# A change to a kernel

A Trainium2 kernel in Tile. Each change is traced through the code before it is run; then its result is given, and at the end why.

## The inputs

From the reference program:

~~~python
D_MODEL = 1024
BATCH = 1
SEQ = 512
DEPTH = 2
DEC_BATCH = 8
DEC_SEQ = 1
PAST_LEN = 512
PAGE_SIZE = 128
N_MIXERS = 2
N_NSA = (DEPTH + 1) // 2
N_SSD = DEPTH // 2
D_FF = 4 * D_MODEL
EPS = 1e-6
NSA_HEADS = 16
NSA_HEAD_DIM = D_MODEL // NSA_HEADS
NSA_KV_HEADS = 4
NSA_REP = NSA_HEADS // NSA_KV_HEADS
NSA_KV_W = 2 * NSA_KV_HEADS * NSA_HEAD_DIM
NSA_IN = NSA_HEADS * NSA_HEAD_DIM + 3 * NSA_KV_W + 3 * NSA_HEADS
CMP_BLOCK = 32
CMP_STRIDE = 16
SEL_BLOCK = 64
SEL_TOPK = 8
WINDOW = 512
Q_BLOCK = 128
SSD_D_INNER = 2 * D_MODEL
SSD_HEAD_DIM = 64
SSD_HEADS = SSD_D_INNER // SSD_HEAD_DIM
SSD_GROUPS = 4
SSD_REP = SSD_HEADS // SSD_GROUPS
SSD_STATE = 128
SSD_CONV_W = 4
SSD_CHUNK = 256
SSD_CONV_DIM = SSD_D_INNER + 2 * SSD_GROUPS * SSD_STATE
SSD_IN = SSD_D_INNER + SSD_CONV_DIM + SSD_HEADS
BIG = 1e30
NEG = -1e30
kernel_name = 'nsa_ssd_hybrid_step'
~~~

The reference program's inputs, by name, type and shape:

~~~text
x_prompt: float32 [1, 512, 1024]
x_sample: float32 [8, 1, 1024]
cache_kv_cmp: float32 [1, 40, 128, 2, 4, 64]
cache_kv_sel: float32 [1, 40, 128, 2, 4, 64]
cache_kv_win: float32 [1, 8, 512, 2, 4, 64]
state_ssm: float32 [1, 8, 32, 64, 128]
state_conv: float32 [1, 8, 3, 3072]
page_table: int32 [8, 4]
c_prompt: float32 [1, 1024]
c_sample: float32 [8, 1024]
ada_w: float32 [2, 1024, 6144]
ada_b: float32 [2, 6144]
norm_w: float32 [2, 2, 1024]
mlp_w1: float32 [2, 1024, 4096]
mlp_w2: float32 [2, 4096, 1024]
nsa_w_in: float32 [1, 1024, 2608]
nsa_w_out: float32 [1, 1024, 1024]
nsa_cmp_pe: float32 [1, 2, 32, 64]
nsa_cmp_w1: float32 [1, 2, 2048, 64]
nsa_cmp_w2: float32 [1, 2, 64, 64]
ssd_w_in: float32 [1, 1024, 5152]
ssd_conv_w: float32 [1, 4, 3072]
ssd_conv_b: float32 [1, 3072]
ssd_dt_bias: float32 [1, 32]
ssd_a_log: float32 [1, 32]
ssd_d: float32 [1, 32]
ssd_norm_w: float32 [1, 2048]
ssd_w_out: float32 [1, 2048, 1024]
final_norm_w: float32 [1024]
~~~

## The kernel

This version passes the check below. Parts that the changes do not touch are left out, as marked.

~~~python
import contextlib
import numpy as np
import concourse.bacc as bacc
import concourse.bass as bass
import concourse.tile as tile
from concourse import mybir
from concourse.bass_utils import run_bass_kernel_spmd
F32 = mybir.dt.float32
F32R = mybir.dt.float32r
I32 = mybir.dt.int32
AF = mybir.ActivationFunctionType
ALU = mybir.AluOpType
AX = mybir.AxisListType
PSUM = bass.MemoryType.PSUM
D = 1024
NB = 8
T = 520
HF = 260
NEG = -1e30
CONST_COLS = [('ident', 128), ('tri', 128), ('e2', 32), ('negq', 128), ('negs', 128), ('selb', 256),
              ('cadd', 128), ('cmul', 128), ('gsum', 128), ('gsel', 16), ('gmask', 4), ('sel2', 16), ('jc', 6)]
CONST_AT = {}
_o = 0
for _n, _w in CONST_COLS:
    CONST_AT[_n] = (_o, _w)
    _o += _w
NCONST = _o
def shape_constants():
    c = np.zeros((128, NCONST), np.float32)
    def put(name, a):
        o, w = CONST_AT[name]
        c[:a.shape[0], o:o + w] = a
    i = np.arange(128)
    put('ident', np.eye(128, dtype=np.float32))
    put('negq', np.where(i[None, :] <= i[:, None], 0.0, NEG))
    put('tri', (i[:, None] <= i[None, :]).astype(np.float32))
    put('negs', np.where(i[:, None] <= i[None, :], 0.0, NEG))
    t = np.arange(4)[None, :, None] * 128 + i[:, None, None]
    ok = (16 * np.arange(32)[None, None, :] + 31 <= t) & (np.arange(32) < 31)
    put('cadd', np.where(ok, 0.0, NEG).reshape(128, 128))
    put('cmul', ok.astype(np.float32).reshape(128, 128))
    j, hc = i // 32, i % 32
    gp, r, e = hc // 8, (hc // 2) % 4, hc % 2
    live = hc < 16
    g = 2 * gp + e
    b = np.arange(8)
    put('selb', np.stack([(b[:, None] == 4 * k + j[None, :]) & live[None, :] for k in range(2)], 1)
        .astype(np.float32).reshape(8, 256))
    put('gsel', ((np.arange(16)[None, :] == (g * 4 + r)[:, None]) & live[:, None]).astype(np.float32))
    put('gmask', ((np.arange(4)[None, :] == g[:, None]) & live[:, None]).astype(np.float32))
    put('gsum', ((j[:, None] == j[None, :]) & (g[:, None] == g[None, :]) & live[:, None] & live[None, :]).astype(np.float32))
    put('sel2', (((j[:, None, None] == np.arange(4)[None, None, :]) & (r[:, None, None] == np.arange(4)[None, :, None])
                  & live[:, None, None]).astype(np.float32)).reshape(128, 16))
    put('e2', (i[:, None] % 32 == np.arange(32)[None, :]).astype(np.float32))
    put('jc', np.broadcast_to(np.arange(1, 7, dtype=np.float32), (128, 6)))
    return c
def cols_of(p, s):
    return np.concatenate([p[:, :256], s[:, :4], p[:, 256:], s[:, 4:]], axis=1)
def chunks(w, kt, nc):
    n = w.shape[1] // nc
    return np.ascontiguousarray(w.reshape(kt, 128, n, nc).transpose(2, 1, 0, 3)).reshape(n, 128, kt * nc)
def head_order():
    return [(2 * gp + e) * 4 + r for gp in range(2) for r in range(4) for e in range(2)]
# ... lines 64 to 108 left out
    def by_group(v, ax):
        t = np.split(v, 24, ax)
        return np.stack([t[k] for g in range(4) for k in (16 + g, 20 + g, 4 * g, 4 * g + 1, 4 * g + 2, 4 * g + 3)], 0)
# ... lines 112 to 122 left out
OUTS = {
# ... lines 124 to 132 left out
    def uncol(a):
        a = a.reshape(a.shape[:-1] + (2, HF))
        p = np.concatenate([a[..., 0, :256], a[..., 1, :256]], -1)
        s = np.concatenate([a[..., 0, 256:], a[..., 1, 256:]], -1)
        return p, s
# ... lines 138 to 152 left out
    def ungroup(a):
        t = [None] * 24
        for g in range(4):
            for n, k in enumerate((16 + g, 20 + g, 4 * g, 4 * g + 1, 4 * g + 2, 4 * g + 3)):
                t[k] = np.moveaxis(a[:, g * 6 + n], 0, -1)
        return np.concatenate(t, -1)
    out.append(ungroup(o['cv_p'])[None, None])
    out.append(ungroup(o['cv_s'])[:, 1:][None])
    return tuple(np.ascontiguousarray(v) for v in out)
NW = 4
NH = 6
U1 = [128, T]
def halves(ap):
    return ap.rearrange("p (h n) -> p h n", h=2)
BOTH = slice(0, 2)
def prompt(ap, hs=BOTH):
    return halves(ap)[:, hs, 0:256]
def sample(ap, hs=BOTH):
    return halves(ap)[:, hs, 256:260]
def tok(c):
    return (c // 2) * HF + (c % 2) * 128
def ck(c):
    return slice(c * 128, (c + 1) * 128)
def run_all(gen):
    for _ in gen:
        pass
class Weaver:
    def __init__(self, gens):
        self.gens = list(gens)
        self.credit = 0.0
    def step(self, n=1.0):
        self.credit += n
        while self.credit >= 1.0 and self.gens:
            self.credit -= 1.0
            try:
                next(self.gens[0])
            except StopIteration:
                self.gens.pop(0)
                self.credit += 1.0
    def finish(self):
        while self.gens:
            run_all(self.gens.pop(0))
class Step:
    def __init__(self, nc, tc, ins, outs):
        self.nc, self.tc, self.I, self.O = nc, tc, ins, outs
        self.n = 0
        self.tags = {}
    @contextlib.contextmanager
    def phase(self, name, tags, space=None):
        kw = {} if space is None else {'space': space}
        with self.tc.tile_pool(name=name, bufs=1, **kw) as pool:
            old = {t: self.tags.get(t) for t in tags}
            for t, b in tags.items():
                if not isinstance(b, str):
                    self.tags[t] = (pool, b, t)
            for t, b in tags.items():
                if isinstance(b, str):
                    self.tags[t] = self.tags[b]
            yield pool
            self.tags.update(old)
    def nm(self, s):
        self.n += 1
        return f"{s}{self.n}"
    def tile(self, tag, shape, dt=F32):
        pool, b, tag = self.tags[tag]
        return pool.tile(list(shape), dt, name=self.nm(tag), tag=tag, bufs=b)
    def U(self, tag, dt=F32):
        return self.tile(tag, U1, dt)
    def const(self, shape, dt=F32, pool=None, name='c'):
        n = self.nm(name)
        return (pool or self.pc).tile(list(shape), dt, name=n, tag=n)
    def small(self, shape, name, bufs=4):
        return self.pc.tile(list(shape), F32, name=self.nm(name), tag=name, bufs=bufs)
    def A(self):
        return self.tile('a', [128, 2, 512])
    def C(self, name):
        o, w = CONST_AT[name]
        for first, t in self.cts:
            if first <= o < first + t.shape[1]:
                return t[:, o - first:o - first + w]
        raise KeyError(name)
    def load_consts(self, t, a, b, q=None):
        o = CONST_AT[a][0]
        e = sum(CONST_AT[b])
        (q or self.load)(t[:, 0:e - o], self.I['const'][:, o:e])
        self.cts.append((o, t[:, 0:e - o]))
    def mm(self, out, lhsT, rhs, start, stop):
        self.nc.tensor.matmul(out, lhsT, rhs, start=start, stop=stop, skip_group_check=True)
    def tr(self, out, in_):
        k = in_.shape[0]
        self.nc.tensor.transpose(out, in_, self.C('ident')[0:k, 0:k])
    def copy(self, out, in_, **kw):
        self.nc.scalar.activation(out, in_, AF.Copy, **kw)
    def act(self, out, in_, f, **kw):
        self.nc.scalar.activation(out, in_, f, **kw)
    def tt(self, out, a, b, op):
        self.nc.vector.tensor_tensor(out, a, b, op=op)
    def ts(self, out, a, s1, s2=None, op0=ALU.mult, op1=None):
        if op1 is None:
            self.nc.vector.tensor_scalar(out, a, s1, None, op0=op0)
        else:
            self.nc.vector.tensor_scalar(out, a, s1, s2, op0=op0, op1=op1)
    def stt(self, out, a, s, b, op0, op1, **kw):
        self.nc.vector.scalar_tensor_tensor(out, a, s, b, op0=op0, op1=op1, **kw)
    def vcopy(self, out, in_):
        self.nc.vector.tensor_copy(out, in_)
    def load(self, out, in_):
        self.nc.sync.dma_start(out, in_)
    def aux(self, out, in_):
        self.nc.gpsimd.dma_start(out, in_)
    def store(self, out, in_):
        self.nc.gpsimd.dma_start(out, in_)
    def load_to(self, n):
        while self.loaded < min(n, len(self.plan)):
            key = self.plan[self.loaded]
            t = self.tile('w', [128, 1024])
            src = self.source(key)
            if callable(src):
                src(t)
            else:
                self.load(t, src)
            self.raw[key] = t
            self.loaded += 1
    def source(self, key):
        I = self.I
        kind, *n = key
        if kind == 'ada':
            return I['ada_w'][n[0], n[1], n[2]]
        if kind == 'w2':
            return I['w2'][n[0], n[1], n[2]]
        if kind == 'w1':
            return I['w1'][n[0], n[1]]
        if kind == 'selk':
            return lambda t: self.pages(t, 'selk', n[0], self.nc.sync)
        return I[kind][n[0]]
    def pages(self, t, name, b, eng):
        v = t.rearrange("p (g c) -> p g c", g=4)
        n = self.pt[0:1, b * 4:b * 4 + 4]
        if name != 'cmp':
            n = t[0:1, 0:4].bitcast(I32)
            self.nc.gpsimd.tensor_copy(n, self.pt[0:1, b * 4:b * 4 + 4])
        rs = [eng.value_load(n[:, g:g + 1], min_val=0, max_val=self.I[name].shape[0] - 1) for g in range(4)]
        for g, r in enumerate(rs):
            eng.dma_start(v[:, g, :], self.I[name][bass.ds(r, 1)].rearrange("a p c -> p (a c)"))
    def get_raw(self, key):
        assert key in self.where, key
        self.load_to(self.where[key] + NW)
        return self.raw.pop(key)
    def split(self, key):
        if key in self.hl:
            return
        r = self.get_raw(key)
        hi = self.tile('wh', [128, 1024], F32R)
        lo = self.tile('wh', [128, 1024], F32R)
        self.copy(hi, r)
        self.tt(lo, r, hi, ALU.subtract)
        self.hl[key] = (hi, lo)
    def ahead(self, key, n=2):
        k = self.order.index(key)
        for x in self.order[k:k + n + 1]:
            if x == 'stop':
                break
            if x not in self.done:
                self.split(x)
                self.done.add(x)
    def weights(self, key):
        self.ahead(key)
        return self.hl.pop(key)
    def unit(self, ps, w, nk, c0, m, rhs, ks=None, hs=(0, 1)):
        hi, lo = w
        hi = hi.rearrange("p (k c) -> p k c", k=nk)
        lo = lo.rearrange("p (k c) -> p k c", k=nk)
        ks = list(range(nk)) if ks is None else ks
        for k in ks:
            xh, xl = rhs[k]
            for n, (ww, xx) in enumerate(((hi, xh), (hi, xl), (lo, xh))):
                for h in hs:
                    self.mm(ps[:m, h, 0:HF], ww[:, k, c0:c0 + m], xx[:, h * HF:(h + 1) * HF],
                            k == 0 and n == 0, k == nk - 1 and n == 2)
            yield
    def product(self, key, h):
        w = self.weights(key)
        ps = self.A()
        run_all(self.unit(ps, w, 8, 0, 128, h))
        return ps
    def first_products(self, keys, h):
        ws = [self.weights(k) for k in keys]
        ps = [self.A() for _ in keys]
        for k in range(8):
            for p, w in zip(ps, ws):
                run_all(self.unit(p, w, 8, 0, 128, h, [k]))
        return ps
    def load_ada(self, l, cg, whole=False):
        ws = []
        if whole:
            for kq in range(4):
                t = self.tile('wh', [128, 1024])
# ... lines 350 to 352 left out
        for kt in range(8):
            t = self.tile('h', [128, 512])
# ... lines 355 to 357 left out
    def ada(self, l, cg, tag='f', ws=None, fine=False):
        ps = self.tile(tag, [128, 512])
# ... lines 360 to 370 left out
        s = self.tile('ad', [128, 512])
        self.copy(s, ps)
        yield
        p = self.tile(tag, [128, 4, 4, 32])
# ... lines 375 to 383 left out
    def norm_to(self, l=None, which=0):
        self.l, self.which = l, which
        if (l, which) != (0, 0):
            self.norm_a()
        self.us = self.small([128, 8, 2, 4], 'us', 1)
        self.xa = []
    def norm_a(self):
        l, which = self.l, self.which
        o = 24 * which
        self.s = self.m[l][:, o:o + 8, :]
        self.a = self.small([128, 8, 9], 'A', 1)
        w = self.nw[:, 2 * l + which, :]
        self.stt(self.a, self.m[l][:, o + 8:o + 16, :], 1.0, w[:, :, None].to_broadcast([128, 8, 9]), ALU.add, ALU.mult)
# ... lines 397 to 413 left out
    def scaled(self, k):
        x = self.X[:, k, :]
        xa = self.U('h' if k < 7 else 'x7')
        self.copy(xa, x, scale=self.a[:, k, 0:1])
        self.tt(self.us[:, k], sample(x), halves(self.a[:, k, 1:9]), ALU.mult)
        self.xa.append(xa)
    def rnorm(self, parts, n, tags, scale=1.0, hs=(0, 1)):
        p = self.tile(tags[0], [128, 512])
# ... lines 422 to 431 left out
        b = self.tile(tags[1], [128, 512])
# ... lines 433 to 439 left out
    def norm(self, tags=('n', 'r'), fill=None):
        r = self.rnorm(self.parts, D, tags)
        next(r)
        if fill:
            next(fill)
        self.r = next(r)
    def boundary(self, tags, cg, ftag):
        ada = self.ada(1, cg, ftag, fine=True)
        for _ in range(8):
            next(ada)
        self.norm(tags, fill=ada)
        next(ada)
        h = self.modulated(lambda: next(ada))
        run_all(ada)
        return h
    def modulated(self, hook=None):
# ... lines 456 to 458 left out
        for k in range(8):
# ... lines 460 to 464 left out
            hi, lo = self.U('h', F32R), self.U('h', F32R)
            self.act(prompt(hi), prompt(x), AF.Identity, bias=s[:, k, 0:1])
            self.copy(sample(hi), self.us[:, k])
            self.stt(prompt(lo), prompt(x), s[:, k, 0:1], prompt(hi), ALU.add, ALU.subtract)
            self.tt(sample(lo), self.us[:, k], sample(hi), ALU.subtract)
            out.append((hi, lo))
# ... lines 471 to 474 left out
    def residual(self, l, gate, k, ps, hs=BOTH):
        g = self.m[l][:, gate * 8 + k, :]
        x = self.X[:, k, :]
        t = self.small([128, 2, 4], 't8')[:, hs]
        self.tt(t, ps[:, hs, 256:260], halves(g[:, 1:9])[:, hs], ALU.mult)
        self.tt(sample(x, hs), sample(x, hs), t, ALU.add)
        self.stt(prompt(x, hs), ps[:, hs, 0:256], g[:, 0:1], prompt(x, hs), ALU.mult, ALU.add)
    def setup(self):
        nc = self.nc
        I = self.I
        self.pt = self.const([1, 32], I32)
        self.load(self.pt, I['pt'])
        self.cts = []
        self.load_consts(self.const([128, 288]), 'ident', 'e2')
        self.cw1 = [self.U('kv') for _ in range(4)]
        for n in range(4):
            self.load(self.cw1[n][:, 0:512], I['cw1'][:, n * 512:(n + 1) * 512])
        self.cmp_raw = {}
        self.cpe = self.const([128, 2, 2, 8], pool=self.pn)
        self.aux(self.cpe.rearrange("p a b c -> p (a b c)"), I['cpe'])
        self.cw2 = self.const([64, 2, 64], pool=self.pn)
        self.aux(self.cw2.rearrange("p a b -> p (a b)"), I['cw2'])
        cin = self.tile('s', [128, 8, 32])
        self.aux(cin.rearrange("p a b -> p (a b)"), I['c'])
        self.adab = self.const([128, 2, 48])
        self.aux(self.adab, I['ada_b'])
        self.nw = self.const([128, 5, 8])
        self.aux(self.nw, I['norm_w'])
        self.X = self.const([128, 8, T])
        self.ones = self.const([128, 128])
        nc.vector.memset(self.ones, 1.0)
        self.eps = self.const([128, 1])
        nc.vector.memset(self.eps, 1e-6)
        self.identR = self.const([128, 128], F32R)
        self.vcopy(self.identR, self.C('ident'))
        self.m = [self.const([128, 48, 9]) for _ in range(2)]
        self.sc = self.const([128, 8, 32])
        th = self.tile('s', [128, 256])
        f = "p a b -> p (a b)"
        self.act(th, cin.rearrange(f), AF.Tanh, scale=0.5)
        self.stt(self.sc.rearrange(f), th, 1.0, cin.rearrange(f), ALU.add, ALU.mult)
        self.ts(self.sc.rearrange(f), self.sc.rearrange(f), 0.5)
    def setup_late(self):
        I = self.I
        wg = self.tile('s', [128, 384])
        self.aux(wg, I['w_gate'])
        self.wg = [self.tile('kv', [128, 384], F32R) for _ in range(2)]
        self.copy(self.wg[0], wg)
        self.tt(self.wg[1], wg, self.wg[0], ALU.subtract)
        t = self.tile('s', [128, 256])
        self.aux(t[:, 0:128], I['const'][:, CONST_AT['negq'][0]:CONST_AT['negq'][0] + 128])
        self.aux(t[:, 128:256], I['const'][:, CONST_AT['negs'][0]:CONST_AT['negs'][0] + 128])
        self.negqR = self.const([128, 128], F32R, self.pn)
        self.vcopy(self.negqR, t[:, 0:128])
        self.negsR = self.const([128, 128], F32R)
        self.vcopy(self.negsR, t[:, 128:256])
        u = self.U('np')
        self.load_consts(u[:, 0:256], 'selb', 'selb', self.aux)
        self.gt = u[:, 256:448].rearrange("p (a b) -> p a b", a=4)
        self.load_consts(self.U('np'), 'cadd', 'jc', self.aux)
    def w1at(self, kv, pp, lo, hi):
        t = self.cw1[kv * 2 + pp // 4]
        return t[:, (pp % 4) * 128 + lo:(pp % 4) * 128 + hi]
    def cmp_bias(self):
        ps = self.tile('t', [64, 2])
        for kv in range(2):
            for n in range(16):
                half, pp = divmod(n, 8)
                self.mm(ps[:, kv:kv + 1], self.w1at(kv, pp, 64 * half, 64 * half + 64),
                        self.cpe[:, kv, half, pp:pp + 1], n == 0, n == 15)
        self.cb = self.const([64, 2], pool=self.pn)
        self.vcopy(self.cb, ps)
        self.w2dup = self.const([64, 2, 64], pool=self.pn)
        for n in range(2):
            self.vcopy(self.w2dup[:, n], self.cw2[:, 0])
    def cmp_hidden(self, ps, kv, n, tag):
        r = "p (a c) -> p a c"
        bs = self.tile('s', [64, 512])[:, 0:n * 32].rearrange(r, c=32)
        src = ps[:, kv, 0:n * 32].rearrange(r, c=32)
        self.act(bs, src[64:128], AF.Identity, bias=self.cb[:, kv:kv + 1])
        pre = self.tile('s', [64, 512])[:, 0:n * 32].rearrange(r, c=32)
        self.nc.gpsimd.memset(pre[:, :, 31:32], 0.0)
        self.tt(pre[:, :, 0:31], src[0:64, :, 0:31], bs[:, :, 1:32], ALU.add)
        th = self.tile(tag, [64, 512])[:, 0:n * 32]
        self.act(th, pre.rearrange("p a c -> p (a c)"), AF.Tanh, scale=0.5)
        self.stt(th, th, 1.0, pre.rearrange("p a c -> p (a c)"), ALU.add, ALU.mult)
        return th
    def load_cmp(self, b, q):
        t = self.tile('cm', [128, 2048])
        self.pages(t, 'cmp', b, q)
        self.cmp_raw[b] = t
    def cmp_sample(self):
        self.KCs = self.U('np')[:, 0:512].rearrange("p (b g c) -> p b g c", b=8, g=2)
        self.tv, th = [], []
        def keys(k):
            pk = self.tile('t', [128, 512])
            self.mm(pk, self.w2dup.rearrange("p a b -> p (a b)"), th[k], True, True)
            for e in range(2):
                src = pk[64 * e:64 * e + 64].rearrange("p (b gp e c) -> p b gp e c", b=4, gp=2, e=2)[:, :, :, e, :]
                self.act(self.KCs[64 * e:64 * e + 64, 4 * k:4 * k + 4], src, AF.Copy, scale=0.5)
        for k in range(2):
            ps = self.A()
# ... lines 577 to 591 left out
    def cmp_values(self, k):
        out = []
        for n in range(2):
            pv = self.tile('f', [32, 512])
            for q in range(8):
                c = n * 8 + q
                self.mm(pv[:, q * 64:(q + 1) * 64], self.tv[k][:, c * 32:(c + 1) * 32], self.cw2[:, 1], True, True)
            v = self.tile('s', [32, 512])
            self.act(v, pv, AF.Copy, scale=0.5)
            out += [v[:, 0:256], v[:, 256:512]]
        return out
    def gates_fin(self, ps):
# ... lines 604 to 607 left out
        p = self.tile('t', [128, 512])
# ... lines 609 to 617 left out
        p = self.tile('t', [128, 2, 3, 16])
        for k in range(2):
            self.mm(p[:, k].rearrange("p r h -> p h r"), self.C('selb')[0:8, k * 128:(k + 1) * 128], gs, True, True)
        t = self.tile('s', [128, 2, 3, 16])
# ... lines 622 to 624 left out
    def q_fin(self, i, ps):
        qa, qb = self.U('q', F32R), self.U('q', F32R)
        va = qa[:, 0:512].rearrange("p (h n) -> p h n", h=2)
        vb = qb[:, 0:512].rearrange("p (h n) -> p h n", h=2)
        s = ps[:, :, 0:256]
        self.copy(va[0:64], s[0:64])
        self.copy(vb[64:128], s[64:128])
        self.tt(va[64:128], s[0:64], va[0:64], ALU.subtract)
        self.tt(vb[0:64], s[64:128], vb[64:128], ALU.subtract)
        self.vcopy(halves(self.qs[:, i, :]), ps[:, :, 256:260])
        self.Q[i] = (qa, qb)
    def qblk_fin(self):
        for e in range(2):
            r = slice(64 * e, 64 * e + 64)
            for gp in range(2):
                o = self.qblk[r, :, gp, gp * 8 + e:gp * 8 + 8:2]
                self.vcopy(o, self.qs[r, gp * 4:gp * 4 + 4, :].rearrange("p r b -> p b r"))
    def kv_raw(self, br, n, ps):
        f = self.U('s')
        self.copy(halves(f), ps[:, :, 0:HF])
        self.store(self.O['kv'][br, n], f)
        return f
# ... lines 647 to 659 left out
    def cmp_prompt(self):
        ps = self.A()
# ... lines 662 to 671 left out
        pk = self.tile('t', [128, 128])
        self.mm(pk, self.w2dup.rearrange("p a b -> p (a b)"), th, True, True)
        pv = self.tile('t', [128, 256])
# ... lines 675 to 705 left out
    def v_fin(self, br, gp, ps):
# ... lines 707 to 709 left out
        p = self.tile('t', [128, 512])
        for t in range(4):
            self.tr(p[:, t * 128:(t + 1) * 128], f[:, tok(t):tok(t) + 128])
        p2 = self.tile('f', [8, 128])
# ... lines 714 to 718 left out
    def att_cmp(self, i):
        gp = i // 4
        s = self.tile('t', [128, 512])
# ... lines 722 to 726 left out
        p = self.tile('pcm', [128, 512])
        self.copy(p, s)
        yield
        s = self.tile('t', [128, 512])
# ... lines 731 to 742 left out
        self.act(p, p, AF.Exp, scale=0.125)
# ... lines 744 to 754 left out
        x = self.tile('t', [128, 512])
        for t in range(4):
            self.tr(x[:, ck(t)], p[:, t].rearrange("p h c -> p (h c)"))
        pt = self.tile('ptc', [128, 512])
# ... lines 759 to 762 left out
    def two(self, w):
        if w <= 256:
            t = self.U('h')
            return [t[:, 0:w], t[:, 256:256 + w]]
        return [self.U('h'), self.U('h')]
    def att_qk(self, n):
# ... lines 769 to 773 left out
        one = self.tile('sc', [128, 2, 256]) if w <= 256 else None
        self.S[n] = []
        for k in range(2):
            s = self.tile('sc', [128, 512]) if one is None else one[:, k]
# ... lines 778 to 799 left out
    def att_scale(self, n):
        i, t, e = n
        w = (t + 1) * 128
        p, z = self.P[n]
        self.nc.vector.reciprocal(z, z)
        h = (2 * (i // 4) + e) * 4 + i % 4
        self.tt(z, z, self.gt[:, t, 3 * h + 1:3 * h + 3], ALU.mult)
        for k in range(2):
            self.ts(p[k][:, 0:w], p[k][:, 0:w], z[:, k:k + 1])
    def att_tr(self, n, k):
        i, t, e = n
        w = (t + 1) * 128
        p, _ = self.P[n]
        x = self.tile('t', [128, 512])
        for j in range(t + 1):
            self.tr(x[:, j * 128:(j + 1) * 128], p[k][:, j * 128:(j + 1) * 128])
        if k == 0:
            self.PT[n] = self.two(w)
        self.copy(self.PT[n][k][:, 0:w], x[:, 0:w])
        if k:
            self.P.pop(n)
    def att_pv(self, i, t):
        gp = i // 4
        pts = [self.PT.pop((i, t, e)) for e in range(2)]
        if t == 0:
            self.Ops = self.tile('o', [128, 512])
# ... lines 826 to 841 left out
    def attention(self, fill, rate):
        items = [(i, t, e) for i in range(8) for t in range(4) for e in range(2)]
        N = len(items)
# ... lines 845 to 863 left out
    def sam_cmp(self):
        s = self.tile('f', [128, 512])
# ... lines 866 to 896 left out
        q = self.tile('f', [128, 512])
# ... lines 898 to 902 left out
        pt = self.tile('ptsc', [32, 256])
# ... lines 904 to 915 left out
        for k in range(2):
            vc = self.cmp_values(k)
            yield
            o = self.tile('f', [128, 256])
# ... lines 920 to 924 left out
    def load_values(self, name, b):
        t = self.tile('wh', [128, 1024])
        if name == 'selv':
            self.pages(t, name, b, self.nc.gpsimd)
        else:
            self.load(t, self.I['winv'][b])
            self.store(self.O['kwin'][1, b], t)
        return t
    def sam_branch(self, br, k, ada):
        sel = br == 1
        s = self.tile('f', [128, 512])
# ... lines 936 to 960 left out
        p = self.tile('s', [128, 512])
        z = self.small([128, 2], 'z2s')
        self.act(p, s, AF.Exp, scale=0.125, bias=m, accum_out=z[:, 0:1])
        pn = self.small([128, 1], 'pn')
        self.act(pn, sn, AF.Exp, scale=0.125, bias=m)
# ... lines 966 to 973 left out
        x = self.tile('f', [128, 512])
        for t in range(4):
            self.tr(x[:, t * 128:(t + 1) * 128], p[:, t * 128:(t + 1) * 128])
        pt = self.tile('s', [128, 512])
        self.copy(pt, x)
        x = self.tile('f', [128, 256])
# ... lines 980 to 983 left out
        o = self.tile('f', [128, 256])
# ... lines 985 to 992 left out
    def sam_fin(self):
# ... lines 994 to 996 left out
        p = self.tile('f', [128, 512])
        for n in range(4):
            self.tr(p[:, ck(n)], self.oacc[:, ck(n)])
        o = self.tile('s', [128, 512])
# ... lines 1001 to 1009 left out
    def sam_put(self):
        for i in range(8):
            hi, lo = self.oh[i]
            self.copy(sample(hi), self.osam[:, i])
            self.tt(sample(lo), self.osam[:, i], sample(hi), ALU.subtract)
    def nsa(self, h, cs):
# ... lines 1016 to 1022 left out
        self.vnew = self.tile('np', [8, 512]).rearrange("p (a b) -> p a b", a=2)
# ... lines 1024 to 1028 left out
        ps = self.A()
# ... lines 1030 to 1046 left out
    def attend(self):
        fill = [self.sam_cmp()]
        cgs = [(0, n) for n in range(4, 12)] + [(1, 0), (1, 1)]
        fill.append(self.ada(*cgs.pop(0)))
        for br, k in SAM_ORDER:
            fill.append(self.sam_branch(br, k, self.ada(*cgs.pop(0))))
        fill.append(self.sam_fin())
        fill += [self.ada(*c) for c in cgs]
        wv = Weaver(fill)
        self.attention(wv, ATT_RATE)
        wv.finish()
        self.sam_put()
    def nsa_out(self):
        h = [self.oh[i] for i in range(8)]
        self.norm_to(0, 1)
        for n in range(8):
            ps = self.product(('w_nout', n), h)
            self.residual(0, 2, n, ps)
            self.square(n)
            self.scaled(n)
        self.oh = {}
    def mlp(self, l, h, cgs, early=None):
        hid = {}
        def hidden_fin(b, n, ps):
            sq = self.U('t')
            self.act(halves(sq), ps[:, :, 0:HF], AF.Relu)
            self.tt(sq, sq, sq, ALU.mult)
            hi, lo = self.U('hid', F32R), self.U('hid', F32R)
            self.copy(hi, sq)
            self.tt(lo, sq, hi, ALU.subtract)
            hid[b, n] = hi, lo
        def hidden(b, n):
            hidden_fin(b, n, self.product(('w1', l, b * 8 + n), h))
        def second(b, n):
            ps = self.product(('w2', l, b, n), [hid[b, k] for k in range(8)])
            self.residual(l, 5, n, ps)
            if b == 3:
                self.square(n)
                if l == 0:
                    self.scaled(n)
        ps = self.first_products([('w1', l, n) for n in range(2)], h)
# ... lines 1088 to 1111 left out
    def ssd_setup(self):
        nc = self.nc
        I = self.I
# ... lines 1115 to 1131 left out
        for g in range(4):
            n = slice(g * 6, g * 6 + 6)
            v = self.tile('t', [128, 144])
            self.aux(v, I['cst'][:, n].rearrange("p a b c -> p (a b c)"))
            nc.gpsimd.tensor_copy(self.SC[:, n, :, 0:3].rearrange("p a b c -> p (a b) c"),
                                  v.rearrange("p (a c) -> p a c", c=3))
        self.CP = self.const([128, 24, 3], pool=pool)
        self.e2R = self.const([128, 32], F32R, pool)
        self.vcopy(self.e2R, self.C('e2'))
        self.act(self.abc, self.abc, AF.Exp)
        self.ts(self.abc, self.abc, -1.0)
        w = self.tile('t', [128, 256])
        self.aux(w, I['w_dt'])
        self.wd = [self.const([128, 256], F32R, pool) for _ in range(2)]
        self.copy(self.wd[0], w)
        self.tt(self.wd[1], w, self.wd[0], ALU.subtract)
    def dt_fin(self, ps):
        nc = self.nc
        f = self.tile('cv', [32, T])
        self.copy(halves(f), ps[0:32, :, 0:HF])
        fs = self.small([32, 2, 4], 'fs', 1)
        self.vcopy(fs, sample(f))
        p = self.tile('s', [128, 5, 32])
        for t in range(4):
            self.tr(p[:, t], f[:, tok(t):tok(t) + 128])
        self.tr(p[0:8, 4], fs.rearrange("p a b -> p (a b)"))
        def tmp():
            return self.tile('dt', [128, 5, 32])
        x = tmp()
        nc.gpsimd.memset(x, 0.0)
        self.vcopy(x[:, 0:4], p[:, 0:4])
        self.vcopy(x[0:8, 4], p[0:8, 4])
        self.tt(x, x, self.dtb[:, None, :].to_broadcast([128, 5, 32]), ALU.add)
        e = tmp()
        self.stt(e, x, -1.0, x, ALU.mult, ALU.max)
        self.act(e, e, AF.Exp, scale=-1.0)
        u = tmp()
        self.ts(u, e, 2.0, None, ALU.add)
        nc.vector.reciprocal(u, u)
        self.tt(e, e, u, ALU.mult)
        self.tt(u, e, e, ALU.mult)
        q = tmp()
        self.ts(q, u, 1.0 / 17)
        for n in (15, 13, 11, 9, 7, 5, 3):
            self.stt(q, q, 1.0 / n, u, ALU.add, ALU.mult)
        self.stt(q, q, 1.0, e, ALU.add, ALU.mult)
        self.ts(q, q, 2.0)
        dt = self.const([128, 5, 32], pool=self.ps)
        self.dt = dt
        self.stt(dt, x, 0.0, q, ALU.max, ALU.add)
        da = tmp()
        self.tt(da, dt, self.abc[:, None, :].to_broadcast([128, 5, 32]), ALU.mult)
        p = self.tile('s', [128, 512])
        d4 = da[:, 0:4].rearrange("p c h -> p (c h)")
        self.mm(p[:, 0:128], self.C('tri'), d4, True, True)
        self.mm(p[:, 128:256], self.ones, d4, True, True)
        dsm = self.small([8, 2, 32], 'dsm', 1)
        self.vcopy(dsm[:, 0], dt[0:8, 4])
        self.act(dsm[:, 1], da[0:8, 4], AF.Exp)
        for k in range(2):
            self.tr(p[0:32, 256 + 8 * k:264 + 8 * k], dsm[:, k])
        ac, ae = self.tile('dt', [128, 128]), self.tile('dt', [128, 128])
        self.copy(ac, p[:, 0:128])
        m = self.m[0].rearrange("p a b -> p (a b)")
        self.nac, self.cd, self.dtde = (m[:, ck(n)].rearrange("p (c h) -> p c h", c=4) for n in range(3))
        fl = "p c h -> p (c h)"
        self.ts(self.nac.rearrange(fl), p[:, 0:128], -1.0)
        self.copy(ae, p[:, 128:256])
        self.act(self.cd.rearrange(fl), p[:, 128:256], AF.Exp)
        self.tt(ae, ae, ac, ALU.subtract)
        self.act(ae, ae, AF.Exp)
        self.tt(self.dtde.rearrange(fl), ae, dt[:, 0:4].rearrange(fl), ALU.mult)
        sdt = self.small([32, 16], 'sdt', 1)
        self.vcopy(sdt, p[0:32, 256:272])
        p = self.tile('s', [128, 512])
        for c in range(4):
            self.tr(p[0:32, c * 128:(c + 1) * 128], ac[:, c * 32:(c + 1) * 32])
        self.ac2 = self.const([128, 512], F32R, self.ps)
        self.copy(self.ac2[0:32], p[0:32, :])
        self.tt(self.ac2[32:64], p[0:32, :], self.ac2[0:32], ALU.subtract)
        self.vcopy(self.ac2[64:128], self.ac2[0:64])
        p = self.tile('s', [128, 512])
        e2 = self.C('e2')
        for q in range(16):
            for e in range(2):
                self.mm(p[64 * e:64 * e + 64, q * 16:q * 16 + 16],
                        e2[0:32, 2 * q + e:2 * q + e + 1].to_broadcast([32, 64]), sdt, True, True)
        self.sdb = self.const([128, 16, 2, 8], pool=self.ps)
        self.copy(self.sdb.rearrange("p a b c -> p (a b c)"), p[:, 0:256])
    def conv(self, n, ps, xs, tag):
        nc = self.nc
        r = self.U('cv')
        nc.gpsimd.memset(r[:, 0:3], 0.0)
        self.copy(r[:, 3:515].rearrange("p (h n) -> p h n", h=2), ps[:, :, 0:256])
        self.vcopy(self.SC[:, n, :, 3].rearrange("p (h n) -> p h n", h=2), ps[:, :, 256:260])
        nc.gpsimd.tensor_copy(self.CP[:, n, :], r[:, 512:515])
        y = self.tile(tag, [128, 512])
        w = self.cvw[:, n, :]
        b = self.cvb[:, n:n + 1]
        self.act(y, r[:, 3:515], AF.Identity, scale=w[:, 3:4], bias=b)
        for k in range(3):
            self.stt(y, r[:, k:k + 512], w[:, k:k + 1], y, ALU.mult, ALU.add)
        th = self.tile('th', [128, 512])
        self.act(th, y, AF.Tanh)
        self.pool_stt(y, th, 1.0, y, ALU.add, ALU.mult)
        t = self.small([128, 8, 4], 'cvs', 2)
        self.tt(t, self.SC[:, n], w[:, None, :].to_broadcast([128, 8, 4]), ALU.mult)
        self.nc.vector.tensor_reduce(xs, t, AX.X, ALU.add)
        self.ts(xs, xs, b, None, ALU.add)
        t = self.small([128, 8], 'cvt', 2)
        self.act(t, xs, AF.Tanh)
        self.stt(xs, t, 1.0, xs, ALU.add, ALU.mult)
        return y
    def pool_stt(self, out, a, s, b, op0, op1):
        self.nc.vector.scalar_tensor_tensor(out, a, s, b, op0=op0, op1=op1)
    def ssd_bc(self, g, first):
        G = {}
        xs = self.small([128, 6, 8], 'xs', 2)
        ps = first.pop() if first else self.product(('w_ssd', 10 * g), self.h)
        B = self.conv(6 * g, ps, xs[:, 0], 'g')
        C = self.conv(6 * g + 1, self.product(('w_ssd', 10 * g + 1), self.h), xs[:, 1], 'g')
        p = self.tile('s', [128, 512])
        for c in range(4):
            self.mm(p[:, ck(c)], B[:, ck(c)], C[:, ck(c)], True, True)
        cb = self.tile('g', [128, 512])
        self.copy(cb, p)
        p = self.tile('s', [128, 512])
        for c in range(4):
            self.tr(p[:, ck(c)], B[:, ck(c)])
        bt = self.tile('g', [128, 512])
        self.copy(bt, p)
        p = self.tile('s', [8, 2, 128])
        for n in range(2):
            self.tr(p[:, n], xs[:, n])
        r = self.tile('th', [8, 2, 128])
        self.vcopy(r, p)
        bc = self.tile('bc', [128, 2, 8, 128])
        d = self.pd.tile([2, 8, 128], F32, name=self.nm('dr'), tag='dr', bufs=2)
        self.load(d.rearrange("a b c -> b a c"), r)
        self.load(bc.rearrange("p a b c -> p (a b c)"), d.rearrange("a b c -> (a b c)").partition_broadcast(128))
        bc = [bc[:, n] for n in range(2)]
        return dict(C=C, cb=cb, bt=bt, xs=xs, bc=bc)
    def ssd_x(self, g, t, G):
        n = 10 * g + 2 + 2 * t
        return self.conv(6 * g + 2 + t, self.product(('w_ssd', n), self.h), G['xs'][:, 2 + t], 'x')
    def ssd_state(self, q):
        w = self.tile('ss', [128, 8, 128])
        self.load(w.rearrange("p b n -> p (b n)"), self.I['ssm'][q])
        return w
    def ssd_pair(self, g, t, X, G, w):
        q = 4 * g + t
        C, cb, bt, xs, bc = (G[k] for k in ('C', 'cb', 'bt', 'xs', 'bc'))
        M = []
        ps = [self.tile('s', [128, 512]) for _ in range(2)]
        for e in range(2):
            r = slice(64 * e, 64 * e + 64)
            self.mm(ps[e], self.e2R[r, 2 * q + e:2 * q + e + 1].to_broadcast([64, 128]), self.ac2[r], True, False)
        for e in range(2):
            self.mm(ps[e].rearrange("p (c l) -> p c l", c=4), self.identR,
                    self.negsR[:, None, :].to_broadcast([128, 4, 128]), False, True)
        for e in range(2):
            h = 2 * q + e
            p = ps[e]
            m = self.tile('M', [128, 512])
            for c in range(4):
                self.act(m[:, ck(c)], p[:, ck(c)], AF.Exp, bias=self.nac[:, c, h:h + 1])
            self.tt(m, m, cb, ALU.mult)
            M.append(m)
        sp = self.tile('sp', [64, 2, 64], F32R)
        self.nc.gpsimd.tensor_copy(sp, self.e2R[0:64, 2 * q:2 * q + 2, None].to_broadcast([64, 2, 64]))
        p = self.tile('s', [128, 512])
        self.mm(p[:, 128:512], sp.rearrange("p a b -> p (a b)"), self.ac2[0:64, 128:512], True, True)
        E = self.tile('E', [128, 512])
        self.act(E[:, 128:512], p[:, 128:512], AF.Exp)
        p = self.tile('s', [128, 512])
        for c in range(4):
            self.tr(p[:, ck(c)], X[:, ck(c)])
        pv = p.rearrange("p (c h d) -> p c h d", c=4, h=2)
        h = slice(2 * q, 2 * q + 2)
        xd = []
        for f in (self.dtde[:, :, h], self.dt[:, 0:4, h]):
            o = self.tile('xd', [128, 512])
            ov = o.rearrange("p (c h d) -> p c h d", c=4, h=2)
            if not xd:
                self.tt(ov, pv, f[:, :, :, None].to_broadcast([128, 4, 2, 64]), ALU.mult)
            else:
                for c in range(4):
                    for e in range(2):
                        self.copy(ov[:, c, e], pv[:, c, e], scale=f[:, c, e:e + 1])
            xd.append(o)
        xde, xdt = xd
        p = self.tile('s', [128, 512])
        for c in range(4):
            self.mm(p[:, ck(c)], bt[:, ck(c)], xde[:, ck(c)], True, True)
        st = self.tile('st', [128, 512])
        self.copy(st[:, 0:128], p[:, 0:128])
        for c in range(1, 4):
            for e in range(2):
                a = slice(c * 128 + 64 * e, c * 128 + 64 * e + 64)
                b = slice(c * 128 - 128 + 64 * e, c * 128 - 64 + 64 * e)
                self.stt(st[:, a], st[:, b], self.cd[:, c, 2 * q + e:2 * q + e + 1], p[:, a], ALU.mult, ALU.add)
        self.store(self.O['ssm_p'][q], st[:, 384:512])
        yd = self.tile('s', [128, 512])
        for c in range(4):
            for e in range(2):
                self.mm(yd[64 * e:64 * e + 64, ck(c)], xdt[:, c * 128 + 64 * e:c * 128 + 64 * e + 64],
                        M[e][:, ck(c)], True, True)
        yo = self.tile('s', [128, 512])
        for c in range(1, 4):
            self.mm(yo[:, ck(c)], st[:, ck(c - 1)], C[:, ck(c)], True, True)
        y = self.U('y')
        self.stt(prompt(y), X.rearrange("p (h n) -> p h n", h=2), self.dsk[:, q:q + 1],
                 yd.rearrange("p (h n) -> p h n", h=2), ALU.mult, ALU.add)
        self.tt(E[:, 128:512], E[:, 128:512], yo[:, 128:512], ALU.mult)
# ... lines 1346 to 1350 left out
        for b in range(8):
            v = w[:, b]
            x = self.tile('xb', [128, 128])
            self.act(x, bc[0][:, b], AF.Copy, scale=x8[:, b:b + 1])
            self.pool_stt(v, v, self.sdb[:, q, 1, b:b + 1], x, ALU.mult, ALU.add)
            self.stt(x, v, 1.0, bc[1][:, b], ALU.mult, ALU.mult, accum_out=ys[:, b:b + 1])
        self.store(self.O['ssm_s'][q], w.rearrange("p b n -> p (b n)"))
        self.stt(sample(y), halves(xs[:, 2 + t]), self.dsk[:, q:q + 1], halves(ys), ALU.mult, ALU.add)
        return y
    def ssd_gate(self, g, t, y):
        q = 4 * g + t
        ps = self.product(('w_ssd', 10 * g + 3 + 2 * t), self.h)
        z = self.U('z')
        v = ps[:, :, 0:HF]
        self.act(halves(z), v, AF.Tanh, scale=0.5)
# ... lines 1366 to 1378 left out
        self.act(hi, y, AF.Copy, scale=w)
        self.stt(lo, y, w, hi, ALU.mult, ALU.subtract)
        self.yh[q] = (hi, lo)
# ... lines 1382 to 1395 left out
    def out_add(self, n, ps):
        a = halves(self.acc[n])
        self.tt(a, a, ps[:, :, 0:HF], ALU.add)
    def out_fin(self, n):
        a = self.acc.pop(n)
        self.tt(a, a, self.ry, ALU.mult)
        g = self.m[1][:, 16 + n, :]
        x = self.X[:, n, :]
        self.stt(prompt(x), prompt(a), g[:, 0:1], prompt(x), ALU.mult, ALU.add)
        t = self.small([128, 2, 4], 't8')
        self.tt(t, sample(a), halves(g[:, 1:9]), ALU.mult)
        self.tt(sample(x), sample(x), t, ALU.add)
        self.square(n, self.nc.gpsimd)
        self.scaled(n)
    def ssd(self, h):
        self.h = h
        self.yh, self.acc = {}, {}
        G = {}
# ... lines 1414 to 1420 left out
        X = {}
# ... lines 1422 to 1441 left out
        ps = [self.A() for _ in range(2)]
# ... lines 1443 to 1461 left out
        self.yh = {}
# ... lines 1463 to 1467 left out
        ps = [self.A() for _ in keys]
        r = None
        def product(n, h, ks):
            run_all(self.unit(ps[n], w[n], 8, 0, 128, hid, ks, (h,)))
# ... lines 1472 to 1488 left out
    def final(self, h, r, rs):
        X = self.X
# ... lines 1491 to 1501 left out
    def make_plan(self):
        E = []
        def ada(l, *cgs):
            for cg in cgs:
                E.extend(('ada', l, cg, k) for k in range(4))
        def w(*key):
            E.append(key)
# ... lines 1509 to 1558 left out
        seen = set()
        def put(k):
            if k not in seen:
                seen.add(k)
                self.plan.append(k)
# ... lines 1564 to 1574 left out
        self.where = {k: n for n, k in enumerate(self.plan)}
        self.raw, self.hl, self.loaded, self.done = {}, {}, 0, set()
    def start(self):
        self.setup()
        with self.phase('start', {'cm': 3}):
# ... lines 1580 to 1585 left out
            def seq(b):
                next(cs)
                if b + 3 < 8:
                    self.load_cmp(b + 3, self.nc.sync)
            def ada(cg):
                run_all(self.ada(0, cg, ws=ws.pop(cg)))
# ... lines 1592 to 1597 left out
            seq(2)
            ws[0] = self.load_ada(0, 0, True)
            self.norm_to(0, 0)
            self.norm(('t', 'o'))
# ... lines 1602 to 1619 left out
    def load_x(self):
        for n in range(2):
            v = slice(4 * n, 4 * n + 4)
            self.load(self.X[:, v].rearrange("p k t -> p (k t)"), self.I['x'][:, v].rearrange("p k t -> p (k t)"))
    def products_phase(self, name):
        return self.phase(name, {'a': 2}, PSUM)
    def build(self, stop=None):
# ... lines 1627 to 1639 left out
                    self.nsa_out()
                    if stop == 'nsa':
                        return
                    h = self.boundary(('t', 'o'), BOUND_CGS[0], 'f')
        with self.tc.tile_pool(name='e', bufs=1) as self.pe:
            with self.phase('m', {'hid': 32, 't': 3, 'ad': 1, 'sq': 2, 'ssq': 1, 'x7': 't'}), \
                    self.phase('mp', {**base, 'f': 2}, PSUM), self.products_phase('ap3'):
                self.mlp(0, h, MLP_CGS, self.ssd_setup)
                if stop == 'mlp':
                    return
                h = self.boundary(('n', 'r'), BOUND_CGS[1], 'f')
            with self.phase('s', {'g': 5, 'cv': 2, 'x': 2, 'th': 2, 'xd': 3, 'st': 2, 'M': 2, 'E': 1, 'y': 1, 'z': 1,
                                  'acc': 8, 'bc': 1, 'ss': 2, 'xb': 3, 'yss': 1, 'yh': 8, 'sp': 1,
                                  'sq': 'M', 'x7': 'M', 'ssq': 'st', 'ad': 'xd', 'dt': 'acc'}) as self.ps, \
                    self.phase('sp', {'s': 4}, PSUM), self.products_phase('ap4'), \
                    self.tc.tile_pool(name='dr', bufs=2, space=bass.MemoryType.DRAM) as self.pd:
                self.ssd(h)
                if stop == 'ssd':
                    return
                h = self.boundary(('s', 's'), BOUND_CGS[2], 's')
        with self.phase('m1', {'hid': 32, 't': 3, 'sq': 2, 'ssq': 1, 'x7': 't'}), \
                self.phase('mp1', {'n': 2, 'r': 2}, PSUM), self.products_phase('ap5'):
            self.mlp(1, h, {})
MLP_CGS = {(0, 2): 3, (0, 6): 5, (1, 2): 6, (2, 2): 8, (2, 6): 9, (3, 3): 11}
SSD_CGS = {}
def ssd_seq():
    out = [('bc', 0), ('x', 0)]
    for q in range(16):
        g, t = divmod(q, 4)
        nxt = [('x', q + 1)] if q < 15 else []
        if t == 3:
            out += [('pair', q)] + ([('bc', g + 1)] if g < 3 else []) + nxt
        else:
            out += nxt + [('pair', q)]
# ... lines 1674 to 1679 left out
SSD_SEQ = ssd_seq()
SAM_ORDER = ((2, 0), (2, 1), (1, 0), (1, 1))
ATT_RATE = 1.2
TR, PV = 2, 5
BOUND_CGS = (2, 4, 10)
OUT_CG = 7
def program(nc, tc, ins, outs, stop=None):
    s = Step(nc, tc, ins, outs)
    with tc.tile_pool(name="c", bufs=1) as s.pc, s.phase('w', {'w': NW, 'wh': NH, 'h': 16}):
        s.build(stop)
        if stop:
            for k in range(8):
                s.load(outs['y'][k], s.X[:, k, :])
def kernel(**inputs):
    x = {k: np.asarray(v) for k, v in inputs.items()}
    arrays = host_inputs(x)
    nc = bacc.Bacc("TRN2", target_bir_lowering=False, num_devices=1)
    ins = {k: nc.dram_tensor(f"in_{k}_dram", v.shape, mybir.dt.from_np(v.dtype), kind="ExternalInput").ap()
           for k, v in arrays.items()}
    outs = {k: nc.dram_tensor(f"out_{k}_dram", s, F32, kind="ExternalOutput").ap() for k, s in OUTS.items()}
    with tile.TileContext(nc) as tc:
        program(nc, tc, ins, outs)
    r = run_bass_kernel_spmd(nc, [{f"in_{k}_dram": v for k, v in arrays.items()}], core_ids=[0])
    return host_outputs({k: np.asarray(r.results[0][f"out_{k}_dram"]) for k in OUTS})
~~~

## The check

Each version is built for the chip and then run in the instruction-level simulator with its race detector on. The run must end, and the outputs must be finite and agree with the reference within bounds. A version can fail by a data race, a semaphore race, a deadlock, NaN or inf, wrong values, a read of memory that it has not written, or a refusal by the build. The simulator fills memory that was never written with NaN and refuses most reads of bytes that still belong to an earlier tile. Tile gives a tile its slot at its first write; tiles of one tag take their slots in the order in which the code first writes them, while other ready work may be reordered; a deadlock over slots is found when the kernel is built.

## Change 1, to the kernel above

~~~diff
--- before.py
+++ after.py
@@ -17,7 +17,8 @@
 T = 520
 HF = 260
 NEG = -1e30
-CONST_COLS = [('ident', 128), ('tri', 128), ('e2', 32), ('negq', 128), ('negs', 128), ('selb', 256),
+BIG = 1e30
+CONST_COLS = [('ident', 128), ('tri', 128), ('e2', 32), ('negq', 128), ('selb', 256),
               ('cadd', 128), ('cmul', 128), ('gsum', 128), ('gsel', 16), ('gmask', 4), ('sel2', 16), ('jc', 6)]
 CONST_AT = {}
 _o = 0
@@ -34,7 +35,6 @@
     put('ident', np.eye(128, dtype=np.float32))
     put('negq', np.where(i[None, :] <= i[:, None], 0.0, NEG))
     put('tri', (i[:, None] <= i[None, :]).astype(np.float32))
-    put('negs', np.where(i[:, None] <= i[None, :], 0.0, NEG))
     t = np.arange(4)[None, :, None] * 128 + i[:, None, None]
     ok = (16 * np.arange(32)[None, None, :] + 31 <= t) & (np.arange(32) < 31)
     put('cadd', np.where(ok, 0.0, NEG).reshape(128, 128))
@@ -521,13 +521,10 @@
         self.wg = [self.tile('kv', [128, 384], F32R) for _ in range(2)]
         self.copy(self.wg[0], wg)
         self.tt(self.wg[1], wg, self.wg[0], ALU.subtract)
-        t = self.tile('s', [128, 256])
+        t = self.tile('s', [128, 128])
         self.aux(t[:, 0:128], I['const'][:, CONST_AT['negq'][0]:CONST_AT['negq'][0] + 128])
-        self.aux(t[:, 128:256], I['const'][:, CONST_AT['negs'][0]:CONST_AT['negs'][0] + 128])
         self.negqR = self.const([128, 128], F32R, self.pn)
         self.vcopy(self.negqR, t[:, 0:128])
-        self.negsR = self.const([128, 128], F32R)
-        self.vcopy(self.negsR, t[:, 128:256])
         u = self.U('np')
         self.load_consts(u[:, 0:256], 'selb', 'selb', self.aux)
         self.gt = u[:, 256:448].rearrange("p (a b) -> p a b", a=4)
@@ -1254,7 +1251,8 @@
         for c in range(4):
             self.mm(p[:, ck(c)], B[:, ck(c)], C[:, ck(c)], True, True)
         cb = self.tile('g', [128, 512])
-        self.copy(cb, p)
+        self.tt(cb.rearrange("p (c l) -> p c l", c=4), p.rearrange("p (c l) -> p c l", c=4),
+                self.C('tri')[:, None, :].to_broadcast([128, 4, 128]), ALU.mult)
         p = self.tile('s', [128, 512])
         for c in range(4):
             self.tr(p[:, ck(c)], B[:, ck(c)])
@@ -1285,24 +1283,19 @@
         ps = [self.tile('s', [128, 512]) for _ in range(2)]
         for e in range(2):
             r = slice(64 * e, 64 * e + 64)
-            self.mm(ps[e], self.e2R[r, 2 * q + e:2 * q + e + 1].to_broadcast([64, 128]), self.ac2[r], True, False)
-        for e in range(2):
-            self.mm(ps[e].rearrange("p (c l) -> p c l", c=4), self.identR,
-                    self.negsR[:, None, :].to_broadcast([128, 4, 128]), False, True)
+            self.mm(ps[e], self.e2R[r, 2 * q + e:2 * q + e + 1].to_broadcast([64, 128]), self.ac2[r], True, True)
         for e in range(2):
             h = 2 * q + e
             p = ps[e]
             m = self.tile('M', [128, 512])
             for c in range(4):
                 self.act(m[:, ck(c)], p[:, ck(c)], AF.Exp, bias=self.nac[:, c, h:h + 1])
-            self.tt(m, m, cb, ALU.mult)
+            self.stt(m, m, BIG, cb, ALU.min, ALU.mult)
             M.append(m)
-        sp = self.tile('sp', [64, 2, 64], F32R)
-        self.nc.gpsimd.tensor_copy(sp, self.e2R[0:64, 2 * q:2 * q + 2, None].to_broadcast([64, 2, 64]))
-        p = self.tile('s', [128, 512])
-        self.mm(p[:, 128:512], sp.rearrange("p a b -> p (a b)"), self.ac2[0:64, 128:512], True, True)
         E = self.tile('E', [128, 512])
-        self.act(E[:, 128:512], p[:, 128:512], AF.Exp)
+        for e in range(2):
+            r = slice(64 * e, 64 * e + 64)
+            self.act(E[r, 128:512], ps[e][r, 128:512], AF.Exp)
         p = self.tile('s', [128, 512])
         for c in range(4):
             self.tr(p[:, ck(c)], X[:, ck(c)])
@@ -1649,7 +1642,7 @@
                     return
                 h = self.boundary(('n', 'r'), BOUND_CGS[1], 'f')
             with self.phase('s', {'g': 5, 'cv': 2, 'x': 2, 'th': 2, 'xd': 3, 'st': 2, 'M': 2, 'E': 1, 'y': 1, 'z': 1,
-                                  'acc': 8, 'bc': 1, 'ss': 2, 'xb': 3, 'yss': 1, 'yh': 8, 'sp': 1,
+                                  'acc': 8, 'bc': 1, 'ss': 2, 'xb': 3, 'yss': 1, 'yh': 8,
                                   'sq': 'M', 'x7': 'M', 'ssq': 'st', 'ad': 'xd', 'dt': 'acc'}) as self.ps, \
                     self.phase('sp', {'s': 4}, PSUM), self.products_phase('ap4'), \
                     self.tc.tile_pool(name='dr', bufs=2, space=bass.MemoryType.DRAM) as self.pd:
~~~

### Trace

1. Hunks in order.
 - Constants: `BIG = 1e30` is added and the 128-column `negs` entry leaves `CONST_COLS`. Offsets after `negq` drop by 128.
 - `shape_constants`: the `put('negs', ...)` line goes.
 - `setup_late`: the staging tile of tag `s` shrinks from [128,256] to [128,128]. One DMA, the `negsR` constant and its copy go.
 - `ssd_bc`: `cb` (tag `g`) is now written by VectorE as `p * tri`, not by a ScalarE copy.
 - `ssd_pair`: the `e2R`/`ac2` matmul closes its own group and the `identR`/`negsR` matmul goes. VectorE now forms min(m, BIG) * cb. The `sp` tile and one PSUM tile of tag `s` go, and `E` is read from `ps[0]` and `ps[1]` by halves.
 - Phase `s`: tag `sp` is dropped.

2. Constant offsets. ident is 0, tri 128, e2 256, negq 288, selb 416, cadd 672. `load_consts(..., 'ident', 'e2')` loads 0 to 288, still exactly [128,288]. `selb` registers (416, 256 wide). `cadd` to `jc` spans 128+128+128+16+4+16+6 = 426 columns, 672 to 1098, inside a U tile of 520. `C(name)` picks the entry with `first <= o < first + t.shape[1]`. The three ranges do not overlap, so no lookup is ambiguous. The host array is sized by `NCONST`, computed from the same list. How `host_inputs` calls it is left out.

3. Are there leftover uses of removed names? The printed uses of `negsR` are its creation and the deleted matmul; the printed uses of `sp` as an SBUF tag are the deleted tile and the deleted entry. The string `'sp'` in `self.phase('sp', {'s': 4}, PSUM)` is a pool name, not that tag. `att_qk` and lines 1346 to 1350 are partly hidden and cannot be checked. `identR` is still made in `setup`.

4. `setup_late` staging. The DMA writes `t[:, 0:128]`, and `vcopy(self.negqR, t[:, 0:128])` reads exactly that. Nothing reads columns 128 to 255 of the smaller tile. Tile supplies the wait.

5. Is `tri` the right mask, and alive in the `ssd` phase? `mm(p[:, ck(c)], B[:, ck(c)], C[:, ck(c)])` gives lhsT.T @ rhs, so p[s,l] has source token s on partitions and target l on columns. `tri` is 1 where i[:,None] <= i[None,:], that is s <= l, the very condition under which the removed `negs` was 0. It sits in the `self.const([128, 288])` tile of pool `c`, open for the whole program, and `dt_fin` already takes `self.C('tri')` in this phase. A transposed mask is ruled out.

6. Operand legality of the new `cb` write. The output is [128,4,128] in SBUF, in0 the same shape in one 2 KiB PSUM bank (512 fp32), in1 an SBUF view with step 0 over c. Only one tensor input is in PSUM; the Trainium skill's PSUM page allows a VectorE instruction one. Both start at partition 0. All 512 columns of `p` were written by four matmuls, each with start True. A later start clears has_written bits and not data, and none of the four accumulates further, so earlier columns stay.

7. Slots of tag `g`. Each group first-writes B, C, cb, bt: indices 4g to 4g+3 over 5 slots. For g=0, 0 to 3 are free slots. For g=1, B takes the fifth, C (5) waits for B of group 0, cb (6) for one of C, cb and bt of group 0. Their last reader in the code is the `yo` matmul of pair 3, which reads C. `ssd_seq` puts `('pair', q)` before `('bc', g + 1)` at t == 3, so that reader is earlier in the code. The same holds for g=3: cb (14) waits for one of C, cb and bt of group 2, last read by pair 11. Moving the writer to VectorE makes no backward wait.

8. The decay matmul. For q=0, e=0: r = 0:64, lhsT is column 0 of `e2R` broadcast to [64,128], rhs `ac2[0:64]`. `e2` is 1 where i % 32 == j, so rows 0 (hi) and 32 (lo) are summed: every output partition holds ac for head 0. For e=1, rows 65 and 97 give head 1, and `ac2[64:128]` is a copy of `ac2[0:64]`. q=15, e=1 uses column 31, the last of 32. Each `ps[e]` has its own bank and one matmul of 512 columns. With start True and stop True there is no later partner expecting an open group. The different row tiles of e=0 and e=1 write different banks.

9. Is `E` the same as before? The old `sp` had column 64e+d equal to `e2R[:, 2q+e]`, so output partition 64e+d carried ac of head 2q+e. The new read takes rows 64e to 64e+63 of `ps[e]`, carrying head 2q+e. Had the mask matmul remained, these values would be spoiled; it is gone. Columns 128 to 511 are written in both halves, and the printed reader `self.tt(E[:, 128:512], ...)` reads just those. Start partitions 0 and 64 match between source and destination.

10. PSUM lifetimes. `ps[0]` and `ps[1]` now live until the `E` activations. Tag `s` has 4 banks. In a pair the first writes are ps0, ps1, X transpose, states, yd, yo: 6 instead of 7. yd (fifth) and yo (sixth) each need a slot that an earlier tile of the tag, such as ps0 or ps1, has freed. Can `E`, with one slot, close a cycle? `E` of pair q+1 waits for pair q's `E[...] * yo` consumers, which need yo of pair q, first written before ps0 of pair q+1. The wait points backward each time. ScalarE makes the exp reads of `m` and `E`, both reads of `ps[e]`, so their order is immaterial.

11. Values above the diagonal. `self.act(m[:, ck(c)], p[:, ck(c)], AF.Exp, bias=self.nac[:, c, h:h + 1])` now computes exp(ac[l] - ac[s]) for s > l too. `da = dt * abc` with `abc` negated after Exp, so ac falls and the difference is positive there. Over 128 tokens a per-token decay near 0.7 already reaches about 89, where fp32 exp overflows. The magnitudes of dt bias and A are not printed, so inf in `m` is possible.

12. Does such an inf reach a result? `self.stt(m, m, BIG, cb, ALU.min, ALU.mult)` evaluates min(inf, 1e30) = 1e30 first, then times cb, which is p * 0 = 0 for s > l. The product is 0, not NaN. For s <= l the exponent is at most about 0, so m is near or below 1 and the clamp does nothing. `M` therefore equals the old product. Operands m and cb both start at partition 0, and the immediate 1e30 fits fp32. The remaining exposure is a check that objects to an intermediate inf in `m` before the clamp. The stated requirement is on finite outputs, and the printed lines do not settle the intermediate case.

13. Neighbours. After the removed Pool copy of `sp`, the next Pool work in the pair is a store, not dependent on it. `xd`, `st`, `yd` read `M`, `X` and `bt` unchanged. SBUF use falls in both phases.

14. Weighing. Masks, heads, halves, slots and offsets all close. The riskiest new access is the unmasked Exp into `m`, possibly overflowing; it is closed for outputs by min with `BIG` followed by a zero of `cb`. The only substantial doubt is a finiteness check on intermediates. The forecast is a pass.

Verdict before the run: it passes the check (chance of passing: 69 in 100).

### Result

The version produced NaN or inf.

~~~text
NonfiniteError: dt.float32@s1958_13221_set:[[512, 128], [1, 128]]_acted has 497 nonfinite elements, 3.033447265625%
~~~

## Trying a fix

Steps 11 and 12 found this: exp of ac[l] - ac[s] overflows for s > l. The message's [128,128] pattern fits one chunk of `p`, a tile of tag `s` (`s1958`); 497 of its 16384 exponentials are nonfinite. Clamping with `BIG` is too late; the exponent needs the clamp.

~~~diff
--- before.py
+++ after.py
@@ -18,5 +18,4 @@
 HF = 260
 NEG = -1e30
-BIG = 1e30
 CONST_COLS = [('ident', 128), ('tri', 128), ('e2', 32), ('negq', 128), ('selb', 256),
               ('cadd', 128), ('cmul', 128), ('gsum', 128), ('gsel', 16), ('gmask', 4), ('sel2', 16), ('jc', 6)]
@@ -1290,6 +1289,7 @@
             m = self.tile('M', [128, 512])
             for c in range(4):
-                self.act(m[:, ck(c)], p[:, ck(c)], AF.Exp, bias=self.nac[:, c, h:h + 1])
-            self.stt(m, m, BIG, cb, ALU.min, ALU.mult)
+                self.ts(m[:, ck(c)], p[:, ck(c)], self.nac[:, c, h:h + 1], 0.0, ALU.add, ALU.min)
+            self.act(m, m, AF.Exp)
+            self.tt(m, m, cb, ALU.mult)
             M.append(m)
         E = self.tile('E', [128, 512])
~~~

VectorE now adds `nac` and takes the minimum with 0 before the exponential, so every value in `m` is at most 1. Above the diagonal the masked `cb` makes it 0; on and below it the exponent was already at most about 0. The exponentials for `E` take nonpositive `ac`. No tile or slot is added, and readers of `ps[e]` stay ahead of its reuse. A second hidden fault remains the small risk. Chance of passing: 91 in 100.

The patched version passed the check.

The run confirms that bounding the exponent at 0 clears the nonfinite result and keeps the outputs within bounds; the patched version was not run on a chip. In the try, "above the diagonal" means s > l; in `p`, with s on partitions and l on columns, that is the part below the diagonal. This cures the overflow at its source. It gives up the `BIG` clamp of the change, and the first reads of `ps[e]` move to VectorE, so Tile must order them against ScalarE's `E` reads of the same bank. Removing `BIG` was not tested alone.

## Why change 1 failed

The deciding rule comes from the message: in this check an activation's own result must be finite, not only the kernel's outputs. `ALU.min` with `BIG` is a later VectorE instruction, so the inf exists before it acts. Before the change, the `identR`/`negsR` matmul added -1e30 where s > l, so Exp gave 0 there.

On a chip, min(inf, 1e30) * 0 is 0 by the code's arithmetic, so likely only the checker objects. This was not run.

The trace in hindsight. Step 12 went wrong. It reached the right instruction, then wrote "The stated requirement is on finite outputs, and the printed lines do not settle the intermediate case". That assumed that only final outputs are tested, although the check lists NaN or inf as a way to fail without limiting it to outputs.

Step 11 left the overflow at "possible". The printed code pointed further. The mask that kept Exp's argument low was removed, and `BIG` changes nothing unless `m` exceeds 1e30, which needs an argument above about 69, on the way to the 88.7 limit. Step 11's own figure of 0.7 per token gives about 89.6 over 128 tokens, and about 88.9 over the 127 that at most separate two tokens of a chunk; both are past that limit. Step 14 then called the risk closed for outputs, named the finiteness check on intermediates as its only substantial doubt, and still forecast a pass.

The counts in steps 2, 7, 8 and 10 hold on recount. The mask direction in step 5 also holds, and the patched version still relies on it: Exp gives 1 where s > l (or nearly 1 if rounding leaves the sum just below 0), and the zeros in `cb` remove it.

To carry over. When a change moves a mask from before an Exp to after it, bound the Exp's argument on the masked half. A clamp in a later instruction does not keep the activation's own result finite for a checker that inspects each result.
